# A change to a kernel

A Trainium2 kernel in Tile for eight cores. Each change is traced through the code before it is run; then its result is given, and at the end why.

## The inputs

From the reference program:

~~~python
D_MODEL = 1024
BATCH = 1
SEQ = 256
DEPTH = 2
N_RET_HEADS = 4
RET_QK_DIM = D_MODEL // N_RET_HEADS
RET_V_DIM = 2 * RET_QK_DIM
RET_QK_TOTAL = N_RET_HEADS * RET_QK_DIM
RET_V_TOTAL = N_RET_HEADS * RET_V_DIM
RET_IN_WIDTH = 2 * RET_QK_TOTAL + 2 * RET_V_TOTAL
RET_CHUNK = 128
ROPE_BASE = 10000.0
POOL_WINDOWS = (2, 4, 8, 16)
POOL_GROUPS = len(POOL_WINDOWS)
POOL_GROUP_WIDTH = D_MODEL // POOL_GROUPS
D_FF = ((8 * D_MODEL // 3 + 255) // 256) * 256
N_EXPERTS = 8
TOP_K = 2
D_FF_EXPERT = 7 * D_MODEL // 2
MOE_BLOCK = 256
N_MOD = 6
EPS = 1e-6
N_A = (DEPTH + 1) // 2
N_B = DEPTH // 2
kernel_name = 'hybrid_retention_pool_moe_adaln'
_drawn_inputs = setup_float32
def setup_float32(seed: int = 0) -> dict:
    key = jax.random.key(0)
    ks = jax.random.split(key, 24)
    f32 = jnp.float32
    nrm = lambda k, shape, s: jax.random.normal(k, shape, f32) * s
    D = D_MODEL
    return {
        'x': nrm(ks[0], (BATCH, SEQ, D), 1.0),
        'c': nrm(ks[1], (BATCH, D), 1.0),
        'ada_w': nrm(ks[2], (DEPTH, D, N_MOD * D), 0.5 * D ** -0.5),
        'ada_b': nrm(ks[3], (DEPTH, N_MOD * D), 0.01),
        'norm_gain': 1.0 + nrm(ks[4], (DEPTH, 2, D), 0.05),
        'ret_w_in': nrm(ks[5], (N_A, D, RET_IN_WIDTH), D ** -0.5),
        'ret_gn_gain': 1.0 + nrm(ks[6], (N_A, RET_V_TOTAL), 0.05),
        'ret_w_out': nrm(ks[7], (N_A, RET_V_TOTAL, D), RET_V_TOTAL ** -0.5),
        'ffn_w_gate': nrm(ks[8], (N_A, D, D_FF), D ** -0.5),
        'ffn_w_up': nrm(ks[9], (N_A, D, D_FF), D ** -0.5),
        'ffn_w_down': nrm(ks[10], (N_A, D_FF, D), D_FF ** -0.5),
        'pool_w': nrm(ks[11], (N_B, POOL_GROUPS, POOL_GROUP_WIDTH, POOL_GROUP_WIDTH), POOL_GROUP_WIDTH ** -0.5),
        'pool_b': nrm(ks[12], (N_B, POOL_GROUPS, POOL_GROUP_WIDTH), 0.01),
        'pool_scale': 1.0 + nrm(ks[13], (N_B, D), 0.1),
        'moe_router': nrm(ks[14], (N_B, D, N_EXPERTS), D ** -0.5),
        'moe_w_gate': nrm(ks[15], (N_B, N_EXPERTS, D, D_FF_EXPERT), D ** -0.5),
        'moe_w_up': nrm(ks[16], (N_B, N_EXPERTS, D, D_FF_EXPERT), D ** -0.5),
        'moe_w_down': nrm(ks[17], (N_B, N_EXPERTS, D_FF_EXPERT, D), D_FF_EXPERT ** -0.5),
        'final_norm_gain': 1.0 + nrm(ks[18], (D,), 0.05),
    }
def setup_float32(seed=0):
    import zlib
    import numpy as np
    out = dict(_drawn_inputs(seed))
    spreads = {}
    factors = {'ada_b': 3.062, 'ret_gn_gain': 5.315, 'pool_b': 23.048, 'pool_scale': 2.676}
    for name, (base, spread) in spreads.items():
        noise = np.random.default_rng([zlib.crc32(name.encode()), seed]).standard_normal(out[name].shape)
        drawn = base * np.exp(spread * noise) if base else spread * noise
        out[name] = __import__('jax').numpy.asarray(drawn.astype(out[name].dtype))
    for name, factor in factors.items():
        out[name] = (out[name] * factor).astype(out[name].dtype)
    return out
def setup_inputs():
    return {k: jnp.asarray(v).astype(jnp.bfloat16) for k, v in setup_float32(0).items()}
~~~

## The kernel

This version passes the check below. Parts that the changes do not touch are left out, as marked.

~~~python
import numpy as np
import ml_dtypes
import concourse.bass as bass
from concourse import mybir
A8 = ("core_a", "core_b", "hbm")
BF = mybir.dt.bfloat16
F32 = mybir.dt.float32
ALU = mybir.AluOpType
ACT = mybir.ActivationFunctionType
AX = mybir.AxisListType
G8 = [list(range(8))]
# ... lines 12 to 19 stand in the diff
        "ffn_w_up": (None, None, A8),
        "ffn_w_down": (None, A8, None),
        "pool_w": (None, ("core_a", "core_b"), None, "hbm"),
        "pool_b": (None, ("core_a", "core_b"), "hbm"),
        "pool_scale": (None, A8),
        "moe_router": (None, A8, None),
        "moe_w_gate": (None, A8, None, None),
        "moe_w_up": (None, A8, None, None),
        "moe_w_down": (None, A8, None, None),
    }
def _consts():
    bf = ml_dtypes.bfloat16
    half = 128
    inv = 10000.0 ** (-np.arange(half, dtype=np.float64) / half)
    ang = inv[:, None] * np.arange(256)[None, :]
    cs = np.concatenate([np.cos(ang), np.cos(ang), np.sin(ang), np.sin(ang)], axis=1)
    ident = np.eye(128)
    lstrict = np.triu(np.ones((128, 128)), 1)
    iota = np.tile(np.arange(128)[None, :], (128, 1))
    zsel = np.zeros((128, 240))
    for p in range(128):
        zsel[p, 112 + p % 16] = 1.0
    x3sel = np.zeros((128, 2, 64))
    for r in range(8):
        for a in range(16):
            x3sel[r * 16 + a, r % 2, (r // 2) * 16 + a] = 1.0
    x3w = np.zeros((128, 2, 192))
    x3w[:, :, 64:128] = x3sel
    qsum = np.zeros((128, 128))
    for p in range(128):
# ... lines 50 to 52 left out
    shared_a = np.concatenate([ident], axis=1)
    shared_b = cs
    shared_c = np.concatenate([lstrict, iota, zsel, x3w.reshape(128, 384), qsum], axis=1)
    t = np.arange(256)
    dec = np.zeros((4, 128, 2, 256))
    band = np.zeros((4, 128, 2, 256))
    for h in range(4):
        lg = np.log1p(-(2.0 ** (-5.0 - h)))
        w = (2, 4, 8, 16)[h]
        for j in range(256):
            d = np.where(t >= j, np.exp(lg * np.maximum(t - j, 0)), 0.0) / 16.0
            dec[h, j % 128, j // 128] = d
            b = np.where((t >= j) & (t - j < w), 1.0 / np.minimum(t + 1.0, w), 0.0)
            b[j] -= 1.0
            band[h, j % 128, j // 128] = b
    sel = np.zeros((8, 8, 128))
    oh = np.zeros((8, 128, 8))
    for k in range(8):
        for r in range(8):
            sel[k, r, :] = 1.0 if r // 2 == k // 2 else 0.0
        oh[k, :, k] = 1.0
    f = lambda a: np.ascontiguousarray(a.astype(bf))
    return dict(a=f(shared_a), b=f(shared_b), c=f(shared_c), dec=f(dec), band=f(band),
                sel=np.ascontiguousarray(sel.astype(np.float32)), oh=np.ascontiguousarray(oh.astype(np.float32)))
def kernel(tc, ins, outs):
    nc = tc.nc
    C = _consts()
    T = {k: nc.inline_tensor(v, name="cst_" + k) for k, v in C.items()}
    SYNC = mybir.DependencyInfo(mybir.DependencyClass.Sync, mybir.DependencyReason.DATA)
    pool = tc.sbuf_pool(name="main", bufs=1)
    with pool as P, tc.sbuf_pool(name="wts", bufs=18) as W, tc.psum_pool(name="ps", bufs=8) as PS:
        def blk():
            return W.tile([128, 4096], BF, tag="w8", name="w8")
        def bank(dtype=F32):
            return PS.tile([128, 512 if dtype == F32 else 1024], dtype, tag="b", name="bk")
        def mm(out, l, r, start, stop):
            nc.tensor.matmul(out, lhsT=l, rhs=r, start=start, stop=stop)
        pid = nc.sync.partition_id()
        hid = nc.sync.snap(pid // 2)
# ... lines 92 to 163 stand in the diff
        sload(band[:], T["band"][bass.ds(hid, 1)].rearrange("o p c f -> (o p) c f"))
        cc_ = P.tile([128, 1008], BF, name="cc_")
        sload(cc_[:], T["c"][:, :])
        lstrict, iota = cc_[:, 0:128], cc_[:, 128:256]
        zsel, qsum = cc_[:, 256:496], cc_[:, 880:1008]
        x3w = cc_[:, 496:880].rearrange("p (h f) -> p h f", h=2)
        oh = P.tile([128, 8], F32, name="oh")
        sload(oh[:], T["oh"][bass.ds(pid, 1)].rearrange("o p f -> (o p) f"))
        rw = P.tile([128, 8], BF, name="rw")
        sload(rw[:], ins["moe_router"][0])
        fgain = P.tile([128, 256], BF, name="fgain")
        fgn = ins["final_norm_gain"].rearrange("(q f) -> q f", q=4)
        for q in range(4):
            for c in range(2):
                sload(fgain[c * 64 + q * 16:c * 64 + q * 16 + 16], fgn[q:q + 1, :].broadcast_to([16, 256]))
        n_early = len(stream)
        WG = ins["moe_w_gate"][0, 0].rearrange("(kc p) f -> p kc f", p=128)
        WU = ins["moe_w_up"][0, 0].rearrange("(kc p) f -> p kc f", p=128)
        WD = ins["moe_w_down"][0, 0].rearrange("(b p) f -> p b f", p=128)
        NG = 7
# ... lines 184 to 194 stand in the diff
        ones8 = P.tile([8, 128], F32, name="ones8")
# ... lines 196 to 201 stand in the diff
        nc.tensor.transpose(tp[:, 0:8], cact[:], ident[0:8, 0:8])
# ... lines 203 to 229 stand in the diff
            with tc.collective(replica_groups=G8, shared_outs=outs_, sems=1) as cc:
                (r,) = cc.sems
                tot = 0
# ... lines 233 to 270 stand in the diff
                    mm(bb[:, b * 256:b * 256 + 256], w[:, kc, b * 128:b * 128 + 128], hn[:, kc, :], kc == 0, kc == 7)
# ... lines 272 to 279 stand in the diff
        vs = P.tile([128, 2, 256], BF, tag="t1", bufs=10, name="vs")
        nc.vector.tensor_copy(out=vs[:].rearrange("p a f -> p (a f)"), in_=bv[:])
        sg0 = P.tile([128, 2, 256], BF, tag="t1", bufs=10, name="sg0")
# ... lines 283 to 289 stand in the diff
        for z in range(2):
            nc.vector.tensor_mul(out=m1[:, z], in0=qk[:, z], in1=cs[:, 0:2])
            nc.vector.tensor_mul(out=m2[:, z], in0=qk[:, z], in1=cs[:, 2:4])
            nc.vector.tensor_sub(out=rq[:, z, 0], in0=m1[:, z, 0], in1=m2[:, z, 1])
            nc.vector.tensor_add(out=rq[:, z, 1], in0=m2[:, z, 0], in1=m1[:, z, 1])
        bs = bank()
        for d in range(2):
            mm(bs[:, 0:256], rq[:, 1, d, 0:128], rq[:, 0, d, :], d == 0, d == 1)
        for d in range(2):
            mm(bs[:, 256:384], rq[:, 1, d, 128:256], rq[:, 0, d, 128:256], d == 0, d == 1)
        pt = P.tile([128, 384], BF, name="pt")
        nc.vector.tensor_mul(out=pt[:, 0:256], in0=bs[:, 0:256], in1=dec[:, 0])
        nc.vector.tensor_mul(out=pt[:, 256:384], in0=bs[:, 256:384], in1=dec[:, 1, 128:256])
        bo = bank()
        for b in range(2):
            mm(bo[:, b * 256:b * 256 + 128], vs[:, 0, b * 128:b * 128 + 128], pt[:, 0:128], True, True)
            mm(bo[:, b * 256 + 128:b * 256 + 256], vs[:, 0, b * 128:b * 128 + 128], pt[:, 128:256], True, False)
            mm(bo[:, b * 256 + 128:b * 256 + 256], vs[:, 1, b * 128:b * 128 + 128], pt[:, 256:384], False, True)
        ob = P.tile([128, 512], BF, tag="t1", bufs=10, name="ob")
        nc.vector.tensor_copy(out=ob[:], in_=bo[:])
        osq = P.tile([128, 512], BF, tag="t1", bufs=10, name="osq")
        nc.scalar.activation(osq[:], bo[:], ACT.Square)
        bst = bank()
        for b in range(2):
            mm(bst[0:1, 0:256], ones[:, 0:1], ob[:, b * 256:b * 256 + 256], b == 0, b == 1)
        for b in range(2):
            mm(bst[0:1, 256:512], ones[:, 0:1], osq[:, b * 256:b * 256 + 256], b == 0, b == 1)
# ... lines 317 to 343 stand in the diff
                bb = bank()
                for b2 in range(2):
                    b = bp * 2 + b2
                    for i, (l, r) in enumerate(chunks):
                        mm(bb[:, b2 * 256:b2 * 256 + 256], l[:, b * 128:b * 128 + 128], r, i == 0, i == len(chunks) - 1)
                dst = part[:, bp * 2:bp * 2 + 2].rearrange("p a f -> p (a f)")
                if bp % 2 == 0:
# ... lines 351 to 368 stand in the diff
            for kc in range(8):
                mm(bb[0:fn, 0:256], fg[:, kc, f0:f0 + fn], hn2[:, kc, :], kc == 0, kc == 7)
            for kc in range(8):
                mm(bb[0:fn, 256:512], fu[:, kc, f0:f0 + fn], hn2[:, kc, :], kc == 0, kc == 7)
# ... lines 373 to 394 stand in the diff
                mm(bz[:, c * 128:c * 128 + 128], hp[:, kc, c * 128:c * 128 + 128], pw[:, kc, :], kc == 0, kc == 1)
        zt = P.tile([128, 256], BF, tag="thb", bufs=5, name="zt")
        nc.vector.tensor_copy(out=zt[:], in_=bz[:, 0:256])
        x2b = P.tile([128, 256], F32, tag="t1", bufs=10, name="x2b")
        nc.vector.tensor_scalar(out=x2b[:], in0=x2[:], scalar1=gb[:], scalar2=None, op0=ALU.add)
        by = bank()
        mm(by[:, 0:128], zt[:, 0:128], band[:, 0, 0:128], True, True)
        mm(by[:, 128:256], zt[:, 0:128], band[:, 0, 128:256], True, False)
        mm(by[:, 128:256], zt[:, 128:256], band[:, 1, 128:256], False, True)
# ... lines 404 to 425 stand in the diff
        nc.scalar.copy(out=x3b[:], in_=x3[:])
        bt = bank(BF)
        for c in range(2):
            nc.tensor.transpose(bt[:, c * 128:c * 128 + 128], u4b[:, c * 128:c * 128 + 128], ident[:])
        for c in range(2):
# ... lines 431 to 437 stand in the diff
            r0, r1, r2 = cc.sems
            i0 = cc.remote_dma_broadcast_einops(str_[:], stt[:], remote_sem=r0, repeat="R p f -> S p R f")
            i1 = cc.remote_dma_broadcast_einops(h4[:], utx[:, 0:2], remote_sem=r1, repeat="R p c f -> S p R c f")
            i2 = 0
            for c in range(2):
                i2 += cc.remote_dma_broadcast_einops(xr[:, c], utx[:, 2 + c], remote_sem=r2, rearrange="R (S a) f -> S (R a) f")
            cc.wait_inc(r0, i0, acquire=[str_[:]])
            cc.wait_inc(r1, i1, acquire=[h4[:]])
            cc.wait_inc(r2, i2, acquire=[xr[:]])
        sm = P.tile([128, 26], F32, name="sm")
        nc.vector.tensor_reduce(out=sm[:], in_=str_[:, :, 0:26].rearrange("p r f -> p f r"), axis=AX.X, op=ALU.add)
        sd4 = P.tile([128, 2], F32, name="sd4")
        nc.scalar.activation(sd4[:], sm[:, 16:18], ACT.Sqrt, bias=epst[:], scale=1.0 / 1024)
        rs4 = P.tile([128, 2], F32, name="rs4")
        nc.vector.reciprocal(out=rs4[:], in_=sd4[:])
        lg = P.tile([128, 2, 8], F32, name="lg")
        mx = P.tile([128, 2, 8], F32, name="mx")
        le = P.tile([128, 2], F32, name="le")
        lt = P.tile([128, 2, 8], F32, name="lt")
        for c in range(2):
            nc.vector.scalar_tensor_tensor(out=lg[:, c], in0=sm[:, c * 8:c * 8 + 8], scalar=rs4[:, c:c + 1], in1=sm[:, 18:26],
                                           op0=ALU.mult, op1=ALU.add)
            nc.vector.max(out=mx[:, c], in_=lg[:, c])
            nc.vector.tensor_mul(out=lt[:, c], in0=lg[:, c], in1=oh[:])
        nc.vector.tensor_reduce(out=le[:], in_=lt[:], axis=AX.X, op=ALU.add)
        mask = P.tile([128, 2], F32, name="mask")
        nc.vector.tensor_tensor(out=mask[:], in0=le[:], in1=mx[:, :, 1], op=ALU.is_ge)
        maskb = P.tile([128, 2], BF, name="maskb")
        nc.vector.tensor_copy(out=maskb[:], in_=mask[:])
        bp_ = bank()
        mm(bp_[:, 0:1], lstrict, maskb[:, 0:1], True, True)
        mm(bp_[:, 1:2], lstrict, maskb[:, 1:2], True, False)
        mm(bp_[:, 1:2], ones[:], maskb[:, 0:1], False, True)
        posm = P.tile([128, 2], F32, name="posm")
        big = P.tile([128, 2], F32, name="big")
        nc.vector.tensor_scalar(out=big[:], in0=mask[:], scalar1=-1000.0, scalar2=1000.0, op0=ALU.mult, op1=ALU.add)
        nc.vector.tensor_add(out=posm[:], in0=bp_[:, 0:2], in1=big[:])
        Gr = P.tile([128, 2, 128], BF, tag="thb", bufs=5, name="Gr")
        for c in range(2):
            nc.vector.tensor_scalar(out=Gr[:, c], in0=iota, scalar1=posm[:, c:c + 1], scalar2=rs4[:, c:c + 1],
                                    op0=ALU.is_equal, op1=ALU.mult)
        df = P.tile([128, 2], F32, name="df")
        nc.vector.tensor_sub(out=df[:], in0=mx[:, :, 0], in1=mx[:, :, 1])
        th = P.tile([128, 2], F32, name="th")
        nc.scalar.activation(th[:], df[:], ACT.Tanh, scale=0.5)
        ist = P.tile([128, 2], F32, name="ist")
        nc.vector.tensor_tensor(out=ist[:], in0=le[:], in1=mx[:, :, 0], op=ALU.is_ge)
        nc.vector.tensor_scalar(out=ist[:], in0=ist[:], scalar1=1.0, scalar2=-0.5, op0=ALU.mult, op1=ALU.add)
        gt = P.tile([128, 2], F32, name="gt")
        nc.vector.tensor_mul(out=gt[:], in0=ist[:], in1=th[:])
        nc.vector.tensor_scalar(out=gt[:], in0=gt[:], scalar1=0.5, scalar2=None, op0=ALU.add)
        Gg = P.tile([128, 2, 128], BF, tag="thb", bufs=5, name="Gg")
        for c in range(2):
            nc.vector.tensor_scalar(out=Gg[:, c], in0=iota, scalar1=posm[:, c:c + 1], scalar2=gt[:, c:c + 1],
                                    op0=ALU.is_equal, op1=ALU.mult)
        bh = [bank(), bank()]
        for r in range(8):
            for c in range(2):
                mm(bh[r // 4][:, (r % 4) * 128:(r % 4) * 128 + 128], h4[:, r, c, :], Gr[:, c], c == 0, c == 1)
        he = P.tile([128, 8, 128], BF, name="he")
# ... lines 498 to 506 stand in the diff
        GT = P.tile([128, 2, 128], BF, name="GT")
        nc.vector.tensor_copy(out=GT[:].rearrange("p c f -> p (c f)"), in_=btg[:, 0:256])
        g2bc = P.tile([128, 1024], F32, tag="ur", name="g2bc")
        for hh in range(2):
# ... lines 511 to 524 stand in the diff
                    for kc in range(8):
                        mm(bgt[:, b * 128:b * 128 + 128], tg[:, kc, b * 128:b * 128 + 128], he[:, kc], kc == 0, kc == 7)
                    for kc in range(8):
                        mm(but[:, b * 128:b * 128 + 128], tu[:, kc, b * 128:b * 128 + 128], he[:, kc], kc == 0, kc == 7)
                sl = P.tile([128, 512], F32, tag="t2", bufs=5, name="sl")
                nc.scalar.activation(sl[:], bgt[:], ACT.Silu)
                ac = P.tile([128, 512], BF, tag="t1", bufs=10, name="ac")
                nc.vector.tensor_mul(out=ac[:], in0=sl[:], in1=but[:])
                for b in range(4):
                    st_, sp_ = (g == 0 and b == 0), (g == NG - 1 and b == 3)
                    mm(by0[:], ac[:, b * 128:b * 128 + 128], td[:, b, 0:512], st_, sp_)
                    mm(by1[:], ac[:, b * 128:b * 128 + 128], td[:, b, 512:1024], st_, sp_)
            ys = P.tile([128, 1024], BF, tag="t2", bufs=5, name="ys")
            nc.vector.tensor_mul(out=ys[:, 0:512], in0=by0[:], in1=g2bc[:, 0:512])
            nc.vector.tensor_mul(out=ys[:, 512:1024], in0=by1[:], in1=g2bc[:, 512:1024])
            part = P.tile([128, 2, 1024], BF, tag="part", name="part")
            for c in range(2):
                for hh in range(2):
                    bb = bank()
                    mm(bb[:], GT[:, c], ys[:, hh * 512:hh * 512 + 512], True, True)
                    if hh == 0:
                        nc.vector.tensor_copy(out=part[:, c, 0:512], in_=bb[:])
                    else:
                        nc.scalar.copy(out=part[:, c, 512:1024], in_=bb[:])
            rec = P.tile([128, 2, 1024], BF, tag="rec", name="rec")
            exchange([(rec[:, c], part[:, c], "rearrange", "R (S a) f -> S (R a) f") for c in range(2)])
            bx = bank()
            for c in range(2):
                for q in range(4):
                    o = 112 - (c * 64 + q * 16)
                    mm(bx[:, 0:256], zsel[:, o:o + 128], rec[:, c, q * 256:q * 256 + 256], c == 0 and q == 0, False)
            for c in range(2):
                for hf in range(2):
                    o = 64 - c * 64
                    mm(bx[:, hf * 128:hf * 128 + 128], x3w[:, hf, o:o + 128], xr[:, c, :], False, c == 1 and hf == 1)
            fsq = P.tile([128, 256], F32, tag="t1", bufs=10, name="fsq")
            fss = P.tile([128, 1], F32, name="fss")
            nc.scalar.activation(fsq[:], bx[:, 0:256], ACT.Square, accum_out=fss[:])
            fsb = P.tile([128, 1], BF, name="fsb")
            nc.vector.tensor_copy(out=fsb[:], in_=fss[:])
            bf_ = bank()
            mm(bf_[:, 0:1], qsum, fsb[:], True, True)
            fsd = P.tile([128, 1], F32, name="fsd")
            nc.scalar.activation(fsd[:], bf_[:, 0:1], ACT.Sqrt, bias=epst[:], scale=1.0 / 1024)
            frs = P.tile([128, 1], F32, name="frs")
            nc.vector.reciprocal(out=frs[:], in_=fsd[:])
            fo = P.tile([128, 256], BF, tag="thb", bufs=5, name="fo")
            nc.vector.scalar_tensor_tensor(out=fo[:], in0=bx[:, 0:256], scalar=frs[:], in1=fgain[:], op0=ALU.mult, op1=ALU.mult)
            fr = P.tile([128, 8, 256], BF, tag="ur", name="fr")
            exchange([(fr[:], fo[:], "repeat", "R p f -> S p R f")])
# ... lines 575 to 579 left out
~~~

## The check

Each version is built for the chip and then run in the instruction-level simulator with its race detector on. The run must end, and the outputs must be finite and agree with the reference within bounds. A version can fail by a data race, a semaphore race, a deadlock, NaN or inf, wrong values, a read of memory that it has not written, or a refusal by the build. The simulator fills memory that was never written with NaN and refuses most reads of bytes that still belong to an earlier tile. Tile gives a tile its slot at its first write; tiles of one tag take their slots in the order in which the code first writes them, while other ready work may be reordered; a deadlock over slots is found when the kernel is built. The race detector takes semaphore waits and drains, with what follows from them, as order. Queue order serves between TensorE's matmuls and transposes, except in the row-tile case below; on another engine it does not order a compute instruction's write after an earlier compute instruction's read, whatever the distance. It also counts as data races, when nothing orders them, two engines on one PSUM bank and 32-partition quadrant, reads included; two matmuls from different row tiles of one tiling mode into one bank and quadrant; and two Pool instructions in which different Q7 cores both read or both write the same 16 partitions, the cores being counted from each operand's start partition. A wait on an engine's compute instruction covers its earlier compute instructions. Most reads of SBUF or PSUM bytes last written under another tensor's name are refused, padding included.

## Change 1, to the kernel above

~~~diff
--- before.py
+++ after.py
@@ -12,8 +12,6 @@
 EPS = 1e-6
 def input_shard_spec():
     return {
-        "x": (None, None, A8),
-        "norm_gain": (None, None, A8),
         "ret_gn_gain": (None, A8),
         "ret_w_out": (None, A8, None),
         "ffn_w_gate": (None, None, A8),
@@ -92,72 +90,78 @@
         pidv = nc.vector.partition_id()
         slot0 = nc.vector.snap((pidv // 2) * 2)
         pida = nc.scalar.partition_id()
+        c8 = P.tile([8, 128], BF, name="c8")
+        nc.scalar.dma_start(out=c8[:], in_=ins["c"].rearrange("o (a f) -> (o a) f", a=8))
         ident = P.tile([128, 128], BF, name="ident")
         nc.scalar.dma_start(out=ident[:], in_=T["a"][:, :])
-        c8 = P.tile([8, 128], BF, name="c8")
-        nc.scalar.dma_start(out=c8[:], in_=ins["c"].rearrange("o (a f) -> (o a) f", a=8))
+        rows = P.tile([128, 128], BF, name="rows")
+        nc.scalar.dma_start(out=rows[0:96], in_=ins["ada_b"].rearrange("l (m f) -> (l m) f", f=128))
+        nc.scalar.dma_start(out=rows[96:128], in_=ins["norm_gain"].rearrange("l j (s f) -> (l j s) f", f=128))
+        rows2 = P.tile([4, 128], BF, name="rows2")
+        nc.gpsimd.dma_start(out=rows2[0:2], in_=ins["ret_gn_gain"].rearrange("o (b f) -> (o b) f", b=2))
+        nc.gpsimd.dma_start(out=rows2[2:3], in_=ins["pool_b"].rearrange("o g f -> (o g) f"))
+        nc.gpsimd.dma_start(out=rows2[3:4], in_=ins["pool_scale"][:, :])
         xin = P.tile([128, 2, 128], BF, name="xin")
-        nc.gpsimd.dma_start(out=xin[:], in_=ins["x"][0].rearrange("(c p) f -> p c f", p=128))
-        rows = P.tile([32, 128], BF, name="rows")
-        ab = ins["ada_b"].rearrange("l (m s f) -> (l m) s f", m=6, s=8)
-        nc.vector.memset(rows[:], 0.0)
-        nc.scalar.dma_start(out=rows[0:12], in_=ab[:, bass.ds(pida, 1), :])
-        nc.scalar.dma_start(out=rows[12:16], in_=ins["norm_gain"].rearrange("l j f -> (l j) f"))
-        nc.gpsimd.dma_start(out=rows[16:18], in_=ins["ret_gn_gain"].rearrange("o (b f) -> (o b) f", b=2))
-        nc.gpsimd.dma_start(out=rows[18:19], in_=ins["pool_b"].rearrange("o g f -> (o g) f"))
-        nc.gpsimd.dma_start(out=rows[19:20], in_=ins["pool_scale"][:, :])
-        def ada_src(l, m0, m1):
-            return ins["ada_w"][l].rearrange("(kc p) (m s f) -> p kc m s f", p=128, m=6, s=8)[:, :, m0:m1, bass.ds(pid, 1), :]
-        aw = {}
         stream = []
+        DEPTH = 4
         def sload(out, in_):
             i = nc.sync.dma_start(out=out, in_=in_)
+            if len(stream) >= DEPTH:
+                tc.add_manual_dep(stream[-DEPTH].ins, i.ins.name, SYNC, reason="stream depth")
             stream.append(i)
             return i
         def part_(t, o, n, **kw):
             v = t[:, o:o + n]
             return v.rearrange("p (a f) -> p a f", **kw) if kw else v
-        def load_ada(t, o, l, m):
-            v = part_(t, o, 1024, a=8)
-            sload(v, ins["ada_w"][l].rearrange("(kc p) (m s f) -> p kc m s f", p=128, m=6, s=8)[:, :, m, bass.ds(pid, 1), :])
-            aw[l, m] = v
+        def kload(dst, src, pieces):
+            n = dst.shape[1]
+            st = n // pieces
+            for i in range(pieces):
+                sload(dst[:, i * st:(i + 1) * st], src[:, i * st:(i + 1) * st])
+        adv = [ins["ada_w"][l].rearrange("(kc p) f -> p kc f", p=128) for l in range(2)]
+        B0 = blk()
+        aA = part_(B0, 0, 2048, a=8)
+        kload(aA, adv[0][:, :, bass.ds(pid * 256, 256)], 2)
+        BX = blk()
+        xf = part_(BX, 0, 2048, a=2)
+        xsrc = ins["x"][0].rearrange("(c p) f -> p c f", p=128)
+        kload(xf, xsrc, 2)
+        xT = part_(BX, 2048, 2048, a=8)
         win = ins["ret_w_in"][0].rearrange("(kc p) f -> p kc f", p=128)
-        B0 = blk()
-        load_ada(B0, 0, 0, 0)
-        load_ada(B0, 1024, 0, 1)
         B1 = blk()
         wq, wk = part_(B1, 0, 2048, a=8), part_(B1, 2048, 2048, a=8)
-        sload(wq, win[:, :, bass.ds(hid * 256, 256)])
-        sload(wk, win[:, :, bass.ds(hid * 256 + 1024, 256)])
-        B2 = blk()
-        wv, wg = part_(B2, 0, 2048, a=8), part_(B2, 2048, 2048, a=8)
-        sload(wv, win[:, :, bass.ds(pid * 256 + 2048, 256)])
-        sload(wg, win[:, :, bass.ds(pid * 256 + 4096, 256)])
-        B8 = blk()
-        cs = part_(B8, 2048, 1024, a=4)
+        kload(wq, win[:, :, bass.ds(hid * 256, 256)], 2)
+        kload(wk, win[:, :, bass.ds(hid * 256 + 1024, 256)], 2)
+        cs = part_(B0, 2048, 1024, a=4)
         sload(cs, T["b"].rearrange("p (a f) -> p a f", a=4))
-        dec = part_(B8, 3072, 512, a=2)
+        dec = part_(B0, 3072, 512, a=2)
         sload(dec, T["dec"][bass.ds(hid, 1)].rearrange("o p c f -> (o p) c f"))
         sel = P.tile([8, 128], F32, name="sel")
         sload(sel[:], T["sel"][bass.ds(pid, 1)].rearrange("o p f -> (o p) f"))
+        B2 = blk()
+        wv, wg = part_(B2, 0, 2048, a=8), part_(B2, 2048, 2048, a=8)
+        kload(wv, win[:, :, bass.ds(pid * 256 + 2048, 256)], 2)
+        kload(wg, win[:, :, bass.ds(pid * 256 + 4096, 256)], 2)
         B3 = blk()
         wo = part_(B3, 0, 2048, a=2)
-        sload(wo, ins["ret_w_out"][0].rearrange("(c p) f -> p c f", p=128))
-        load_ada(B0, 2048, 0, 2)
-        load_ada(B0, 3072, 0, 3)
-        load_ada(B3, 2048, 0, 4)
-        load_ada(B3, 3072, 0, 5)
+        kload(wo, ins["ret_w_out"][0].rearrange("(c p) f -> p c f", p=128), 2)
+        sload(xin[:], xsrc[:, :, bass.ds(pid * 128, 128)])
+        BB = blk()
+        aB = part_(BB, 0, 4096, a=8)
+        kload(aB, adv[0][:, :, bass.ds(pid * 512 + 2048, 512)], 4)
         B4, B5, B6 = blk(), blk(), blk()
         fg = part_(B4, 0, 2816, a=8)
-        sload(fg, ins["ffn_w_gate"][0].rearrange("(kc p) f -> p kc f", p=128))
+        kload(fg, ins["ffn_w_gate"][0].rearrange("(kc p) f -> p kc f", p=128), 2)
         fu = part_(B5, 0, 2816, a=8)
-        sload(fu, ins["ffn_w_up"][0].rearrange("(kc p) f -> p kc f", p=128))
+        kload(fu, ins["ffn_w_up"][0].rearrange("(kc p) f -> p kc f", p=128), 2)
         fd = part_(B6, 0, 3072, a=3)
-        sload(fd[:, 0:2], ins["ffn_w_down"][0, 0:256].rearrange("(c p) f -> p c f", p=128))
+        kload(fd[:, 0:2], ins["ffn_w_down"][0, 0:256].rearrange("(c p) f -> p c f", p=128), 2)
         sload(fd[0:96, 2], ins["ffn_w_down"][0, 256:352])
-        B7 = blk()
-        for m in range(6):
-            load_ada(B7 if m < 4 else B8, (m % 4) * 1024, 1, m)
+        BC, BD = blk(), blk()
+        aC = part_(BC, 0, 4096, a=8)
+        kload(aC, adv[1][:, :, bass.ds(pid * 768, 512)], 4)
+        aD = part_(BD, 0, 2048, a=8)
+        kload(aD, adv[1][:, :, bass.ds(pid * 768 + 512, 256)], 2)
         pw = P.tile([128, 2, 128], BF, name="pw")
         sload(pw[:], ins["pool_w"][0, 0].rearrange("(c p) f -> p c f", p=128))
         band = P.tile([128, 2, 256], BF, name="band")
@@ -184,11 +188,9 @@
         moe_w = []
         def load_moe(g):
             tg, tu, td = (part_(blk(), 0, 4096, a=a) for a in (8, 8, 4))
-            for (t, s) in ((tg, WG), (tu, WU)):
-                for hf in range(2):
-                    sload(t[:, :, hf * 256:hf * 256 + 256], s[:, :, g * 512 + hf * 256:g * 512 + hf * 256 + 256])
-            for hf in range(2):
-                sload(td[:, hf * 2:hf * 2 + 2], WD[:, g * 4 + hf * 2:g * 4 + hf * 2 + 2, :])
+            kload(tg, WG[:, :, g * 512:g * 512 + 512], 4)
+            kload(tu, WU[:, :, g * 512:g * 512 + 512], 4)
+            kload(td, WD[:, g * 4:g * 4 + 4, :], 4)
             moe_w.append((tg, tu, td))
         ones = P.tile([128, 128], BF, name="ones")
         nc.vector.memset(ones[:], 1.0)
@@ -196,6 +198,8 @@
         nc.vector.memset(ones8[:], 1.0)
         epst = P.tile([128, 1], F32, name="epst")
         nc.vector.memset(epst[:], EPS)
+        for g in range(2):
+            load_moe(g)
         cact = P.tile([8, 128], BF, name="cact")
         nc.scalar.activation(cact[:], c8[:], ACT.Silu)
         tp = bank(BF)
@@ -203,27 +207,33 @@
         ccol = P.tile([128, 8], BF, name="ccol")
         nc.vector.tensor_copy(out=ccol[:], in_=tp[:, 0:8])
         tp2 = bank(BF)
-        nc.tensor.transpose(tp2[:, 0:32], rows[:], ident[0:32, 0:32])
-        cols = P.tile([128, 32], F32, name="cols")
-        nc.vector.tensor_copy(out=cols[:], in_=tp2[:, 0:32])
-        tp3 = bank(BF)
-        for c in range(2):
-            nc.tensor.transpose(tp3[:, c * 128:c * 128 + 128], xin[:, c, :], ident[:])
-        x0 = P.tile([128, 256], F32, tag="x", bufs=3, name="x0")
-        nc.vector.tensor_copy(out=x0[:], in_=tp3[:, 0:256])
-        mods = P.tile([128, 12], F32, name="mods")
-        def do_mod(l, ms):
+        nc.tensor.transpose(tp2[:, 0:128], rows[:], ident[:])
+        nc.tensor.transpose(tp2[:, 128:132], rows2[:], ident[0:4, 0:4])
+        cols = P.tile([128, 132], F32, name="cols")
+        nc.vector.tensor_copy(out=cols[:], in_=tp2[:, 0:132])
+        mods = P.tile([128, 12, 8], F32, name="mods")
+        modf = mods[:].rearrange("p m s -> p (m s)")
+        own = P.tile([128, 12], F32, name="own")
+        def mod_cols(ws, name):
             pm = bank()
-            for i, m in enumerate(ms):
-                for kc in range(8):
-                    mm(pm[:, i:i + 1], aw[l, m][:, kc, :], ccol[:, kc:kc + 1], kc == 0, kc == 7)
-            c0 = l * 6 + ms[0]
-            n = len(ms)
-            nc.vector.tensor_add(out=mods[:, c0:c0 + n], in0=pm[:, 0:n], in1=cols[:, c0:c0 + n])
+            i = 0
+            for w in ws:
+                for b in range(w.shape[2] // 128):
+                    for kc in range(8):
+                        mm(pm[:, i:i + 1], w[:, kc, b * 128:b * 128 + 128], ccol[:, kc:kc + 1], kc == 0, kc == 7)
+                    i += 1
+            t = P.tile([128, i], F32, name=name)
+            nc.vector.tensor_copy(out=t[:], in_=pm[:, 0:i])
+            r = P.tile([128, 8, i], F32, name=name + "r")
+            return t, r
+        def mod_finish(r, c0, n):
+            nc.vector.tensor_add(out=modf[:, c0:c0 + 8 * n], in0=r[:].rearrange("p r j -> p (r j)"), in1=cols[:, c0:c0 + 8 * n])
+            m0, m1 = c0 // 8, c0 // 8 + n
+            nc.vector.tensor_copy(out=own[:, m0:m1], in_=mods[:, m0:m1, bass.ds(pidv, 1)].rearrange("p m o -> p (m o)"))
         def acol(l, m, gi, name):
-            a = P.tile([128, 1], F32, name=name)
-            nc.vector.scalar_tensor_tensor(out=a[:], in0=mods[:, l * 6 + m:l * 6 + m + 1], scalar=1.0,
-                                           in1=cols[:, 12 + gi:13 + gi], op0=ALU.add, op1=ALU.mult)
+            a = P.tile([128, 8], F32, name=name)
+            nc.vector.scalar_tensor_tensor(out=a[:], in0=mods[:, l * 6 + m], scalar=1.0,
+                                           in1=cols[:, 96 + gi * 8:104 + gi * 8], op0=ALU.add, op1=ALU.mult)
             return a
         def exchange(items):
             outs_ = [d for d, _, _, _ in items]
@@ -233,38 +243,53 @@
                 for d, s, kind, pat in items:
                     tot += cc.remote_dma_broadcast_einops(d, s, remote_sem=r, **{kind: pat})
                 cc.wait_inc(r, tot, acquire=outs_)
-        def norm_send(xk, a, l, msh, tag):
-            u = P.tile([128, 258], BF, tag="un", bufs=2, name="u" + tag)
+        def norm_send(xk, xb, tag):
             sq = P.tile([128, 256], BF, tag="thb", bufs=5, name="sq" + tag)
             nc.scalar.activation(sq[:], xk[:], ACT.Square)
-            nc.vector.tensor_scalar(out=u[:, 0:256], in0=xk[:], scalar1=a[:], scalar2=None, op0=ALU.mult)
-            nc.vector.tensor_copy(out=u[:, 256:258], in_=mods[:, l * 6 + msh:l * 6 + msh + 1].broadcast_to([128, 2]))
             ps = bank()
             mm(ps[0:1, 0:256], ones[:, 0:1], sq[:], True, True)
             ss = P.tile([1, 256], F32, tag="t1", bufs=10, name="ss" + tag)
             nc.vector.tensor_copy(out=ss[:], in_=ps[0:1, 0:256])
-            ur = P.tile([128, 8, 258], BF, tag="ur", name="ur" + tag)
+            ur = P.tile([128, 8, 256], BF, tag="ur", name="ur" + tag)
             sr = P.tile([8, 256], F32, tag="t1", bufs=10, name="sr" + tag)
-            exchange([(sr[:], ss[:], "repeat", "R p f -> S (R p) f"),
-                      (ur[:], u[:], "repeat", "R p f -> S p R f")])
+            return ur, sr, [(ur[:], xb[:], "repeat", "R p f -> S p R f"),
+                            (sr[:], ss[:], "repeat", "R p f -> S (R p) f")]
+        def norm_stat(sr, tag):
             pb = bank()
             mm(pb[:, 0:256], ones8[:], sr[:], True, True)
             sd = P.tile([128, 256], F32, tag="t1", bufs=10, name="sd" + tag)
             nc.scalar.activation(sd[:], pb[:, 0:256], ACT.Sqrt, bias=epst[:], scale=1.0 / 1024)
             rs = P.tile([128, 256], F32, tag="t1", bufs=10, name="rs" + tag)
             nc.vector.reciprocal(out=rs[:], in_=sd[:])
-            return ur, rs
-        def norm_chunk(ur, rs, kc, hn, dst):
+            return rs
+        def norm_chunk(src, rs, out, a, sh):
             t = P.tile([128, 256], BF, tag="nt", bufs=4, name="nt")
-            nc.vector.tensor_mul(out=t[:], in0=ur[:, kc, 0:256], in1=rs[:])
-            nc.scalar.activation(hn[:, dst, :], t[:], ACT.Identity, bias=ur[:, kc, 256:257])
-        do_mod(0, [0, 1])
+            nc.vector.tensor_mul(out=t[:], in0=src, in1=rs[:])
+            nc.scalar.activation(out, t[:], ACT.Identity, scale=a, bias=sh)
+        ssq = P.tile([128, 2], F32, name="ssq")
+        sqx = P.tile([128, 2, 1024], BF, tag="hn", name="sqx")
+        for c in range(2):
+            nc.scalar.activation(sqx[:, c], xf[:, c], ACT.Square, accum_out=ssq[:, c:c + 1])
+        sdx = P.tile([128, 2], F32, name="sdx")
+        nc.scalar.activation(sdx[:], ssq[:], ACT.Sqrt, bias=epst[:], scale=1.0 / 1024)
+        rsx = P.tile([128, 2], F32, name="rsx")
+        nc.vector.reciprocal(out=rsx[:], in_=sdx[:])
+        mA, mAr = mod_cols([aA], "mA")
+        exchange([(mAr[:], mA[:], "repeat", "R p f -> S p R f")])
+        for c in range(2):
+            nc.vector.tensor_scalar(out=xf[:, c], in0=xf[:, c], scalar1=rsx[:, c:c + 1], scalar2=None, op0=ALU.mult)
+        hn = P.tile([128, 8, 256], BF, tag="hn", name="hn1")
+        mod_finish(mAr, 0, 2)
         a1 = acol(0, 1, 0, "a1")
-        ur, rs = norm_send(x0, a1, 0, 0, "n1")
-        hn = P.tile([128, 8, 256], BF, tag="hn", name="hn1")
+        for kp in range(4):
+            bx_ = bank(BF)
+            for k2 in range(2):
+                for c in range(2):
+                    nc.tensor.transpose(bx_[:, k2 * 256 + c * 128:k2 * 256 + c * 128 + 128], xf[:, c, (kp * 2 + k2) * 128:(kp * 2 + k2) * 128 + 128], ident[:])
+            kc = kp * 2
+            nc.vector.tensor_scalar(out=hn[:, kc], in0=bx_[:, 0:256], scalar1=a1[:, kc:kc + 1], scalar2=modf[:, kc:kc + 1], op0=ALU.mult, op1=ALU.add)
+            nc.scalar.activation(hn[:, kc + 1], bx_[:, 256:512], ACT.Identity, scale=a1[:, kc + 1:kc + 2], bias=modf[:, kc + 1:kc + 2])
         bq, bk_, bg, bv = bank(), bank(), bank(), bank()
-        for kc in range(8):
-            norm_chunk(ur, rs, kc, hn, kc)
         for (bb, w) in ((bq, wq), (bk_, wk), (bg, wg)):
             for b in range(2):
                 for kc in range(8):
@@ -272,8 +297,12 @@
         for c in range(2):
             for kc in range(8):
                 mm(bv[:, c * 256:c * 256 + 256], hn[:, kc, c * 128:c * 128 + 128], wv[:, kc, :], kc == 0, kc == 7)
-        do_mod(0, [2, 3, 4, 5])
-        a2 = acol(0, 4, 1, "a2")
+        mB, mBr = mod_cols([aB], "mB")
+        tp3 = bank(BF)
+        for c in range(2):
+            nc.tensor.transpose(tp3[:, c * 128:c * 128 + 128], xin[:, c, :], ident[:])
+        x0 = P.tile([128, 256], F32, tag="x", bufs=3, name="x0")
+        nc.vector.tensor_copy(out=x0[:], in_=tp3[:, 0:256])
         qk = P.tile([128, 2, 2, 256], BF, tag="t2", bufs=5, name="qk")
         nc.scalar.copy(out=qk[:, 0].rearrange("p a f -> p (a f)"), in_=bq[:])
         nc.scalar.copy(out=qk[:, 1].rearrange("p a f -> p (a f)"), in_=bk_[:])
@@ -283,7 +312,7 @@
         nc.scalar.activation(sg0[:].rearrange("p a f -> p (a f)"), bg[:], ACT.Silu)
         sg = P.tile([128, 2, 256], BF, tag="t1", bufs=10, name="sg")
         for b in range(2):
-            nc.vector.tensor_scalar(out=sg[:, b], in0=sg0[:, b], scalar1=cols[:, 16 + b:17 + b], scalar2=None, op0=ALU.mult)
+            nc.vector.tensor_scalar(out=sg[:, b], in0=sg0[:, b], scalar1=cols[:, 128 + b:129 + b], scalar2=None, op0=ALU.mult)
         m1 = P.tile([128, 2, 2, 256], BF, tag="t2", bufs=5, name="m1")
         m2 = P.tile([128, 2, 2, 256], BF, tag="t2", bufs=5, name="m2")
         rq = P.tile([128, 2, 2, 256], BF, tag="t2", bufs=5, name="rq")
@@ -317,27 +346,33 @@
         gst = P.tile([1, 512], F32, tag="t2", bufs=5, name="gst")
         nc.vector.tensor_copy(out=gst[:], in_=bst[0:1, :])
         gsr = P.tile([8, 512], F32, tag="t2", bufs=5, name="gsr")
-        exchange([(gsr[:], gst[:], "repeat", "R p f -> S (R p) f")])
+        t1 = P.tile([128, 2, 256], BF, tag="t1", bufs=10, name="t1_")
+        nc.vector.tensor_mul(out=t1[:].rearrange("p b f -> p (b f)"), in0=ob[:], in1=sg[:].rearrange("p b f -> p (b f)"))
+        exchange([(gsr[:], gst[:], "repeat", "R p f -> S (R p) f"),
+                  (mBr[:], mB[:], "repeat", "R p f -> S p R f")])
         bgs = bank()
         mm(bgs[:], sel[:], gsr[:], True, True)
-        mu = P.tile([128, 512], F32, tag="t2", bufs=5, name="mu")
-        nc.vector.tensor_scalar(out=mu[:], in0=bgs[:], scalar1=1.0 / 512, scalar2=None, op0=ALU.mult)
         mu2 = P.tile([128, 256], F32, tag="t1", bufs=10, name="mu2")
-        nc.vector.tensor_mul(out=mu2[:], in0=mu[:, 0:256], in1=mu[:, 0:256])
+        nc.scalar.activation(mu2[:], bgs[:, 0:256], ACT.Square, scale=1.0 / 512)
         var = P.tile([128, 256], F32, tag="t1", bufs=10, name="var")
-        nc.vector.tensor_sub(out=var[:], in0=mu[:, 256:512], in1=mu2[:])
+        nc.vector.scalar_tensor_tensor(out=var[:], in0=bgs[:, 256:512], scalar=1.0 / 512, in1=mu2[:], op0=ALU.mult, op1=ALU.subtract)
         nc.vector.tensor_scalar(out=var[:], in0=var[:], scalar1=0.0, scalar2=None, op0=ALU.max)
         gsd = P.tile([128, 256], F32, tag="t1", bufs=10, name="gsd")
         nc.scalar.activation(gsd[:], var[:], ACT.Sqrt, bias=epst[:], scale=1.0)
         grs = P.tile([128, 256], F32, tag="t1", bufs=10, name="grs")
         nc.vector.reciprocal(out=grs[:], in_=gsd[:])
+        murs = P.tile([128, 256], F32, tag="t1", bufs=10, name="murs")
+        nc.vector.scalar_tensor_tensor(out=murs[:], in0=bgs[:, 0:256], scalar=1.0 / 512, in1=grs[:], op0=ALU.mult, op1=ALU.mult)
         y = P.tile([128, 2, 256], BF, tag="t1", bufs=10, name="y")
         for b in range(2):
-            d1 = P.tile([128, 256], F32, tag="t1", bufs=10, name=f"d1{b}")
-            nc.vector.tensor_sub(out=d1[:], in0=ob[:, b * 256:b * 256 + 256], in1=mu[:, 0:256])
-            nc.vector.tensor_mul(out=d1[:], in0=d1[:], in1=grs[:])
-            nc.vector.tensor_mul(out=y[:, b], in0=d1[:], in1=sg[:, b])
-        def proj_rs(chunks, tag):
+            ya = P.tile([128, 256], BF, tag="nt", bufs=4, name="ya")
+            nc.vector.tensor_mul(out=ya[:], in0=t1[:, b], in1=grs[:])
+            yb = P.tile([128, 256], BF, tag="nt", bufs=4, name="yb")
+            nc.vector.tensor_mul(out=yb[:], in0=sg[:, b], in1=murs[:])
+            nc.vector.tensor_sub(out=y[:, b], in0=ya[:], in1=yb[:])
+        mod_finish(mBr, 16, 4)
+        a2 = acol(0, 4, 1, "a2")
+        def proj_rs(chunks, tag, extra=[]):
             part = P.tile([128, 8, 256], BF, tag="part", name="pa" + tag)
             rec = P.tile([128, 8, 256], BF, tag="rec", name="re" + tag)
             for bp in range(4):
@@ -351,18 +386,25 @@
                     nc.vector.tensor_copy(out=dst, in_=bb[:])
                 else:
                     nc.scalar.copy(out=dst, in_=bb[:])
-            exchange([(rec[:], part[:], "rearrange", "R p S f -> S p R f")])
+            exchange([(rec[:], part[:], "rearrange", "R p S f -> S p R f")] + extra)
             bb = bank()
             for r in range(8):
                 mm(bb[:, 0:256], ident[:], rec[:, r, :], r == 0, r == 7)
             return bb
         bb = proj_rs([(wo[:, 0], y[:, 0]), (wo[:, 1], y[:, 1])], "o")
-        x1 = P.tile([128, 256], F32, tag="x", bufs=3, name="x1")
-        nc.vector.scalar_tensor_tensor(out=x1[:], in0=bb[:, 0:256], scalar=mods[:, 2:3], in1=x0[:], op0=ALU.mult, op1=ALU.add)
-        ur, rs = norm_send(x1, a2, 0, 3, "n2")
+        def residual(bb, g, xo, name):
+            xb = P.tile([128, 256], BF, tag="un", bufs=2, name=name + "b")
+            nc.vector.scalar_tensor_tensor(out=xb[:], in0=bb[:, 0:256], scalar=g, in1=xo[:], op0=ALU.mult, op1=ALU.add)
+            xn = P.tile([128, 256], F32, tag="x", bufs=3, name=name)
+            nc.vector.scalar_tensor_tensor(out=xn[:], in0=bb[:, 0:256], scalar=g, in1=xo[:], op0=ALU.mult, op1=ALU.add)
+            return xb, xn
+        x1b, x1 = residual(bb, own[:, 2:3], x0, "x1")
+        ur, sr, ex = norm_send(x1, x1b, "n2")
+        exchange(ex)
+        rs = norm_stat(sr, "n2")
         hn2 = P.tile([128, 8, 256], BF, tag="hn", name="hn2")
         for kc in range(8):
-            norm_chunk(ur, rs, kc, hn2, kc)
+            norm_chunk(ur[:, kc, :], rs, hn2[:, kc, :], a2[:, kc:kc + 1], mods[:, 3, kc:kc + 1])
         act = P.tile([128, 3, 256], BF, name="fact")
         for b, (f0, fn) in enumerate(((0, 128), (128, 128), (256, 96))):
             bb = bank()
@@ -373,22 +415,29 @@
             st = P.tile([128, 256], F32, tag="t1", bufs=10, name="fst")
             nc.scalar.activation(st[0:fn], bb[0:fn, 0:256], ACT.Silu)
             nc.vector.tensor_mul(out=act[0:fn, b], in0=st[0:fn], in1=bb[0:fn, 256:512])
-        do_mod(1, [0, 1, 2, 3, 4, 5])
+        mC, mCr = mod_cols([aC, aD], "mC")
+        bb = proj_rs([(fd[:, 0], act[:, 0]), (fd[:, 1], act[:, 1]), (fd[0:96, 2], act[0:96, 2])], "f", [(mCr[:], mC[:], "repeat", "R p f -> S p R f")])
+        x2b_, x2 = residual(bb, own[:, 5:6], x1, "x2")
+        ur, sr, ex = norm_send(x2, x2b_, "n3")
+        exchange(ex)
+        mod_finish(mCr, 48, 6)
         a3 = acol(1, 1, 2, "a3")
         a4 = acol(1, 4, 3, "a4")
         gs = P.tile([128, 1], F32, name="gs")
-        nc.vector.tensor_mul(out=gs[:], in0=mods[:, 8:9], in1=cols[:, 19:20])
+        nc.vector.tensor_mul(out=gs[:], in0=own[:, 8:9], in1=cols[:, 131:132])
         gb = P.tile([128, 1], F32, name="gb")
-        nc.vector.tensor_mul(out=gb[:], in0=gs[:], in1=cols[:, 18:19])
-        bb = proj_rs([(fd[:, 0], act[:, 0]), (fd[:, 1], act[:, 1]), (fd[0:96, 2], act[0:96, 2])], "f")
-        x2 = P.tile([128, 256], F32, tag="x", bufs=3, name="x2")
-        nc.vector.scalar_tensor_tensor(out=x2[:], in0=bb[:, 0:256], scalar=mods[:, 5:6], in1=x1[:], op0=ALU.mult, op1=ALU.add)
-        ur, rs = norm_send(x2, a3, 1, 0, "n3")
+        nc.vector.tensor_mul(out=gb[:], in0=gs[:], in1=cols[:, 130:131])
+        a4o = P.tile([128, 1], F32, name="a4o")
+        nc.vector.tensor_copy(out=a4o[:], in_=a4[:, bass.ds(pidv, 1)])
+        ap3 = P.tile([128, 2, 2], F32, name="ap3")
+        nc.vector.tensor_copy(out=ap3[:, 0], in_=a3[:, bass.ds(slot0, 2)])
+        nc.vector.tensor_copy(out=ap3[:, 1], in_=mods[:, 6, bass.ds(slot0, 2)])
+        hs = P.tile([128, 2, 256], BF, name="hs")
+        nc.vector.tensor_copy(out=hs[:], in_=ur[:, bass.ds(slot0, 2), :])
+        rs = norm_stat(sr, "n3")
         hp = P.tile([128, 2, 256], BF, tag="t1", bufs=10, name="hp")
-        hs = P.tile([128, 2, 258], BF, name="hs")
-        nc.vector.tensor_copy(out=hs[:], in_=ur[:, bass.ds(slot0, 2), :])
-        for c in range(2):
-            norm_chunk(hs, rs, c, hp, c)
+        for c in range(2):
+            norm_chunk(hs[:, c, :], rs, hp[:, c, :], ap3[:, 0, c:c + 1], ap3[:, 1, c:c + 1])
         bz = bank()
         for c in range(2):
             for kc in range(2):
@@ -404,22 +453,20 @@
         x3 = P.tile([128, 256], F32, tag="x", bufs=3, name="x3")
         nc.vector.scalar_tensor_tensor(out=x3[:], in0=by[:, 0:256], scalar=gs[:], in1=x2b[:], op0=ALU.mult, op1=ALU.add)
         u4 = P.tile([128, 256], F32, tag="t1", bufs=10, name="u4")
-        nc.vector.tensor_scalar(out=u4[:], in0=x3[:], scalar1=a4[:], scalar2=None, op0=ALU.mult)
+        nc.vector.tensor_scalar(out=u4[:], in0=x3[:], scalar1=a4o[:], scalar2=None, op0=ALU.mult)
         sq4 = P.tile([128, 256], BF, tag="thb", bufs=5, name="sq4")
         nc.scalar.activation(sq4[:], x3[:], ACT.Square)
         rwf = P.tile([128, 8], F32, name="rwf")
         nc.vector.tensor_copy(out=rwf[:], in_=rw[:])
         shb = P.tile([128, 128], F32, tag="thb", bufs=5, name="shb")
-        nc.vector.tensor_copy(out=shb[:], in_=mods[:, 9:10].broadcast_to([128, 128]))
+        nc.vector.tensor_copy(out=shb[:], in_=own[:, 9:10].broadcast_to([128, 128]))
         bl = bank()
         for c in range(2):
             mm(bl[:, c * 8:c * 8 + 8], u4[:, c * 128:c * 128 + 128], rwf[:], True, True)
             mm(bl[:, 16 + c:17 + c], sq4[:, c * 128:c * 128 + 128], ones[:, 0:1], True, True)
         mm(bl[:, 18:26], shb[:], rwf[:], True, True)
-        stt = P.tile([128, 28], F32, name="stt")
+        stt = P.tile([128, 26], F32, name="stt")
         nc.vector.tensor_copy(out=stt[:, 0:26], in_=bl[:, 0:26])
-        nc.vector.tensor_copy(out=stt[:, 26:27], in_=mods[:, 9:10])
-        nc.vector.tensor_copy(out=stt[:, 27:28], in_=mods[:, 11:12])
         u4b = P.tile([128, 256], BF, tag="thb", bufs=5, name="u4b")
         nc.scalar.copy(out=u4b[:], in_=u4[:])
         x3b = P.tile([128, 256], BF, tag="thb", bufs=5, name="x3b")
@@ -431,7 +478,7 @@
             nc.tensor.transpose(bt[:, 256 + c * 128:256 + c * 128 + 128], x3b[:, c * 128:c * 128 + 128], ident[:])
         utx = P.tile([128, 4, 128], BF, tag="t1", bufs=10, name="utx")
         nc.vector.tensor_copy(out=utx[:].rearrange("p a f -> p (a f)"), in_=bt[:, 0:512])
-        str_ = P.tile([128, 8, 28], F32, name="str_")
+        str_ = P.tile([128, 8, 26], F32, name="str_")
         h4 = P.tile([128, 8, 2, 128], BF, tag="hn", name="h4")
         xr = P.tile([128, 2, 128], BF, name="xr")
         with tc.collective(replica_groups=G8, shared_outs=[str_[:], h4[:], xr[:]], sems=3) as cc:
@@ -498,9 +545,9 @@
         for r in range(8):
             src = bh[r // 4][:, (r % 4) * 128:(r % 4) * 128 + 128]
             if r % 2 == 0:
-                nc.vector.tensor_scalar(out=he[:, r], in0=src, scalar1=str_[:, r, 26:27], scalar2=None, op0=ALU.add)
+                nc.vector.tensor_scalar(out=he[:, r], in0=src, scalar1=mods[:, 9, r:r + 1], scalar2=None, op0=ALU.add)
             else:
-                nc.scalar.activation(he[:, r], src, ACT.Identity, bias=str_[:, r, 26:27])
+                nc.scalar.activation(he[:, r], src, ACT.Identity, bias=mods[:, 9, r:r + 1])
         btg = bank(BF)
         for c in range(2):
             nc.tensor.transpose(btg[:, c * 128:c * 128 + 128], Gg[:, c], ident[:])
@@ -511,14 +558,16 @@
             bgx = bank()
             for r4 in range(4):
                 dg = P.tile([128, 128], BF, tag="dg", bufs=2, name="dg")
-                nc.vector.tensor_scalar(out=dg[:], in0=ident[:], scalar1=str_[:, hh * 4 + r4, 27:28], scalar2=None, op0=ALU.mult)
+                nc.vector.tensor_scalar(out=dg[:], in0=ident[:], scalar1=mods[:, 11, hh * 4 + r4:hh * 4 + r4 + 1], scalar2=None, op0=ALU.mult)
                 mm(bgx[:, r4 * 128:r4 * 128 + 128], ones[:], dg[:], True, True)
             nc.scalar.copy(out=g2bc[:, hh * 512:hh * 512 + 512], in_=bgx[:])
-        for g in range(NG):
+        for g in range(2, 6):
             load_moe(g)
         if True:
             by0, by1 = bank(), bank()
             for g in range(NG):
+                if g == 1:
+                    load_moe(6)
                 tg, tu, td = moe_w[g]
                 bgt, but = bank(), bank()
                 for b in range(4):
~~~

### Trace

1. The hunks, in order.
- Shard spec: `x` and `norm_gain` become full on every core.
- Small loads: `rows` grows to [128,128]; `rows2` [4,128] is new; the memset of `rows` goes.
- Stream: `sload` gains a manual edge four loads back. `kload` splits loads. Tag `w8` now has B0, BX, B1, B2, B3, BB, B4, B5, B6, BC, BD.
- MoE: groups 0-1 load early, 2-5 after `g2bc`, 6 inside the loop.
- Modulation: `mods` is [128,12,8], with `own`, `mod_cols`, `mod_finish` and receive tiles `mAr`, `mBr`, `mCr`.
- Norm 1 is local, through `sqx` (tag `hn`), `ssq`, `rsx` and four `bx_` banks.
- Group norm is refactored: `t1_`, `murs`, `ya`, `yb`; `mu` and `d1` go.
- `residual`, `norm_send`/`norm_stat` and the pool slices change; `stt`/`str_` shrink to 26 columns.

2. Are the row tables fully written? `rows[0:96]` takes `ada_b` as 2·48 rows and `rows[96:128]` takes `norm_gain` as 2·2·8 = 32. All 128 partitions are covered, so the memset is not missed. `rows2` gets rows 0-1, 2 and 3; the `pool_b` shard is [1,1,128], one row. Transposes fill `tp2` columns 0-127 and 128-131, and `cols` reads exactly 132. The second transpose has K=4 and starts at row 0, a different tiling mode from K=128. It outputs four bf16 columns, an even run starting on a 4-byte boundary, which the Trainium skill's PSUM page gives as the case where transposed elements land at their own addresses.

3. Do the modulation indices agree? On core R, `aA` holds columns R·256 to R·256+255, flat blocks 2R and 2R+1. `mAr` flattened as (r j) gives blocks 0..15, added to `cols[:, 0:16]`: m=0 and 1. `aB` starts at 2048 = block 16, four per core: 16..47, m=2..5. `aC` and `aD` give R·768 plus 512 plus 256, six blocks: 48+6R+j up to 95. Core 7 ends at 5376+768 = 6144, in bounds. `own` copies rows 0-1, 2-5 and 6-11, each after its `modf` add. Reads of own 2 and 5 follow `mod_finish(mBr, 16, 4)`; 8 and 9 follow `mod_finish(mCr, 48, 6)`. `a3` uses `cols[:, 112:120]`, layer 1's first gain.

4. Can `pm` lose partial sums? Each column runs kc=0..7 before the next starts. A later start clears bits in the bank but not data, and the earlier column is already complete. The last column (i=5 of `mC`) closes with kc==7 before the copy.

5. Do `w8` slots deadlock? Early tiles: 11. Groups 0-1 add 6, making 17 of 18, so no early load waits. Groups 2-5 add 12: 29 first writes, needing 11 releases, exactly the early tiles, all of whose readers stand earlier in code. Group 6 needs three more; `load_moe(6)` stands at g==1, after every group-0 matmul is traced, so group 0's three tiles are releasable. `moe_w` then holds 0..6 in order before `moe_w[6]` is read. The stream edge always points back four loads, so it adds no cycle.

6. Does `kload` divide evenly? Widths 8/2, 2/2, 8/4 and 4/4 give steps 4, 1, 2 and 1; nothing is left unloaded. `fd[0:96, 2]` keeps its own load, and readers use only 0:96. `xT` is never read or written. `cs` and `dec` take B0 bytes beyond `aA`'s 2048 elements, up to 3584.

7. Norm 1. ScalarE writes `sqx` and the fp32 `ssq`; `xf` is scaled in place afterwards, and Tile orders that write after the Square reads. For kp=0, `bx_` columns 0-255 are chunk 0 over both token halves, and 256-511 chunk 1; kp=3 gives chunks 6 and 7. Output is chunk·a1+shift, legal as per-partition fp32 scalars. DVE and ScalarE both read one `bx_` bank; Tile serializes that pair. `sqx` precedes `hn1` in tag `hn` and has no reader, so the slot frees.

8. Group norm algebra: var = bgs₂/512 − (bgs₁/512)². y = ob·sg·grs − sg·mu·grs, equal to the removed form. Each DVE instruction has one PSUM input. In tag `t1`: `vs`, `sg0`, `sg`, `ob`, `osq`, `t1_`, `mu2`, `var`, `gsd`, `grs` fill ten; `murs` is eleventh and `vs` has been released by the `bo` matmuls. `y` is twelfth, after `sg0`. In `t2`, `gsr` is sixth, after `qk` is done. `nt` takes ya, yb twice, exactly four, before the norm chunks reuse it.

9. PSUM banks: bq, bk_, bg, bv, pm and `tp3` make six of eight. `bgs` stays until `murs`, with nothing else held that needs it freed.

10. Exchanges. `mBr` rides with `gsr`, `mCr` with `rec`; both are in `outs_` and acquired by `wait_inc` over the summed total. `mod_finish` stands after each. `ur` n3 waits for n2's chunk readers, and `hs` reads it before `g2bc` takes the slot. `str_` is 26 wide and `stt` is wholly written; columns 26-27 have no remaining reader. The Trainium skill does not say that an 8-byte run per partition is illegal for a remote copy; the helper is not printed.

11. SBUF space is close. `wts`: 18·8192 = 147456. Main tags: t1 10240, t2 10240, thb 2560, nt 2048, un 1024, ur 4096, x 3072, hn 4096, part 4096, rec 4096, dg 512 = 46080. Singles, padded to 32: first loads 1536; sel through fgain 4640; ones through `own` 2080; mod tiles 480; a's and norm-1 statistics 224; pt and act 2304; gs, gb, a4o, ap3 128; hs 1024; rwf, stt, str_, xr 1504; router scalars 672; he and GT 2560; final scalars 128. These come to 17280, main 63360. The sum is 210816 against about 208 KiB (the skill's SBUF page: active size less the descriptor scratch): about 2,000 spare. Lines left out at the end could add a little.

12. Residuals: `x1b` (bf16) and `x1` (fp32) both read `bb`; `x` has three slots, and `x3` takes `x0`'s after `x1`. `pidv` bounds the `own` slice to 0..7; `slot0` is even and at most 6, so two columns fit. Numerics shift by bf16 rounding.

13. Weighing: no printed line gives a certain fault. The riskiest new access is group 6's refill of `w8`, closed by `if g == 1: load_moe(6)` after group 0's readers. Residual risks are the thin space margin, tiny remote copies and routing sensitivity to rounding. The forecast is a pass.

Verdict before the run: it passes the check (chance of passing: 77 in 100).

### Result

The version deadlocked.

~~~text
concourse.bass_interp.DeadlockException: Deadlock detected!
Core 0, ins I-122, InstDMACopy from kernel.py::108 deadlocked waiting for instruction I-128, InstDMACopy from kernel.py::108 to complete in instruction I-122
Core 0, ins I-123, InstDMACopy from kernel.py::108 deadlocked waiting for instruction I-129, InstDMACopy from kernel.py::108 to complete in instruction I-123
Core 0, ins I-128, InstDMACopy from kernel.py::108 deadlocked waiting for instruction I-125, InstDMACopy from concourse/ker
~~~

## Trying a fix

The message has a lower-numbered load waiting for a higher-numbered one: I-122 for I-128 and I-123 for I-129, all four from `kernel.py::108`, which by the hunk counts is `i = nc.sync.dma_start(out=out, in_=in_)` in `sload`. The third line, I-128 waiting for I-125, is cut. The added line `tc.add_manual_dep(stream[-DEPTH].ins, i.ins.name, SYNC, ...)` names the older load as the instruction that depends and the new load as the one it needs. So the first `aA` piece waits for the load four places later, likely the first `wq` piece, which stands behind it in the code. Step 5 took the edge to point back; it points forward. The repair must make the new load wait for the fourth load before it. This is the only printed manual edge, so swapping its two ends suffices and keeps the depth limit.

~~~diff
--- before.py
+++ after.py
@@ -108,5 +108,5 @@
             i = nc.sync.dma_start(out=out, in_=in_)
             if len(stream) >= DEPTH:
-                tc.add_manual_dep(stream[-DEPTH].ins, i.ins.name, SYNC, reason="stream depth")
+                tc.add_manual_dep(i.ins, stream[-DEPTH].ins.name, SYNC, reason="stream depth")
             stream.append(i)
             return i
~~~

With the ends swapped every stream edge runs from a later load to an earlier one, so the first four loads can start and each further one waits only for traced predecessors. Slot waits for groups 2 to 6 also need only earlier readers. No tile, byte or bank is added. What remains is what the deadlock hid: a race around the new exchanges, the small remote copies, or a routing flip from bf16 rounding. A pass is more likely than not. Chance of passing: 77 in 100.

The patched version passed the check.

The run confirms that the direction of the one edge was the fault and that no second fault lay behind it for the check; the patched version was not run on a chip. The patch cures the fault. It keeps the depth limit, the split loads and the rest of the change, and gives up nothing that the change set out to do. The risks that the forecast named did not show, though no run tested those hunks alone.

## Why change 1 failed

The rule that decides the case is the argument order of `add_manual_dep`: the first argument is the instruction that waits, the second names the one it waits for. The message and the repaired run together bear it out. Before the change `sload` made no manual edge, so the stream loads had only the order that Tile derived from the code, in which a load waits for earlier work.

On a chip. The build stops while the instructions are being ordered, so no program exists and nothing reaches a chip.

The trace in hindsight. Step 5 went wrong. "The stream edge always points back four loads, so it adds no cycle" took the direction from the label "stream depth" and from `stream[-DEPTH]`, without asking which argument waits. Step 1 had likewise recorded only "a manual edge four loads back".

The printed line passes the old load as an object and the new one only by name, which hints that the edge is recorded on the old load. That does not settle the direction by itself, but the open question should have been asked, since one of its two answers is a certain deadlock when the stream loads first write `w8` tiles, which take their slots in the order in which the code first writes them. No call of `add_manual_dep` stands in the printed lines before the change, so no passing use vouched for the order.

The space sum of step 11 adds up, and the patched version, with the same tiles, shows that they fit. Step 13 then ranked narrow risks and never mentioned this edge. Its "no printed line gives a certain fault" was false.

To carry over. To carry over, when a change adds a manual dependency between two instructions, establish which argument waits, and test both readings: if the older instruction would wait for a younger one that must itself come after it, by data or by the order in which tiles of one tag take their slots, the build deadlocks.
